# A change to a kernel

A Trainium2 kernel in raw Bass. Each change is traced through the code before it is run; then its result is given, and at the end why.

## The inputs

From the reference program:

~~~python
D_MODEL = 1024
BATCH = 1
SEQ = 1024
DEPTH = 1
GRID_W = 64
CTX_LEN = 256
N_MIXERS = 3
HY_ORDER = 2
HY_FILTER_WIDTH = 64
HY_EMB_DIM = 33
HY_INNER_MLPS = 2
HY_DECAY_TARGET = 1e-2
HY_SHORT_DECAY_PCT = 0.3
HY_LONG_DECAY_PCT = 1.5
RW_HEAD_DIM = 64
RW_HEADS = D_MODEL // RW_HEAD_DIM
RW_DECAY_LORA = max(32, int(round(1.8 * D_MODEL ** 0.5 / 32)) * 32)
RW_A_LORA = max(32, int(round(1.8 * D_MODEL ** 0.5 / 32)) * 32)
RW_GATE_LORA = max(32, int(round(0.6 * D_MODEL ** 0.8 / 32)) * 32)
RW_GN_EPS = 64e-5
FN_GROUPS = 8
FN_GROUP_DIM = D_MODEL // FN_GROUPS
N_EXPERTS = 16
EC_CAPACITY = 2
D_FF_EXPERT = 2 * D_MODEL
LN_EPS = 1e-5
ADALN_EPS = 1e-6
DEEPNORM_ALPHA = (2 * DEPTH) ** 0.25
DEEPNORM_BETA = (8 * DEPTH) ** -0.25
F32 = jnp.float32
CHUNK = 64
CONV_W = 5
POOL_WINDOWS = (2, 4, 8, 16)
POOL_DIM = D_MODEL // 4
POOL_GROUP = POOL_DIM // len(POOL_WINDOWS)
SSD_DIM = 3 * D_MODEL // 8
SSD_HEAD_DIM = 64
SSD_HEADS = SSD_DIM // SSD_HEAD_DIM
SSD_GROUPS = 2
def setup_inputs(seed=0):
    out = dict(first_inputs(seed))
    for name, value in second_inputs(seed + 1).items():
        if name != "x":
            out[name + "_2"] = value
    return out
def setup_inputs(seed=0):
    import zlib
    import numpy as np
    out = dict(_drawn_inputs(seed))
    spreads = {}
    factors = {'hy_b_in': 2.868,
     'hy_conv_b': 3.181,
     'hy_f_freq': 8.0,
     'hy_b_out': 3.708,
     'ctx_2': 4.204,
     'c_ctx_2': 6.07,
     'norm1_g_2': 3.027,
     'norm2_g_2': 5.609,
     'pool_scale_2': 7.371,
     'ssd_conv_b_2': 8.0,
     'ssd_d_2': 200.0,
     'ssd_norm_g_2': 5.367,
     'gdn_norm_g_2': 8.0}
    for name, (base, spread) in spreads.items():
        noise = np.random.default_rng([zlib.crc32(name.encode()), seed]).standard_normal(out[name].shape)
        drawn = base * np.exp(spread * noise) if base else spread * noise
        out[name] = __import__('jax').numpy.asarray(drawn.astype(out[name].dtype))
    for name, factor in factors.items():
        out[name] = (out[name] * factor).astype(out[name].dtype)
    return out
~~~

## The kernel

This version passes the check below. Parts that the changes do not touch are left out, as marked.

~~~python
import math
from collections import namedtuple
from contextlib import ExitStack
import concourse.bass as bass
import numpy as np
from concourse import mybir
F32 = mybir.dt.float32
U32 = mybir.dt.uint32
ALU = mybir.AluOpType
ACT = mybir.ActivationFunctionType
AX_X = mybir.AxisListType.X
ds = bass.ds
P = 128
D = 1024
KT = D // P
T = 1024
TT = T // P
BANK = 512
HALF = T // BANK
GRID_W = 64
ROWS = T // GRID_W
CTX = 256
# ... lines 23 to 30 left out
KINDS = 3
Q = 256
NQ = D // Q
# ... lines 34 to 40 left out
EW = 512
# ... lines 42 to 45 left out
COLS = {}
def _place_columns():
    at = 0
# ... lines 49 to 52 left out
        COLS[name] = (at, n)
# ... lines 54 to 59 left out
def signals(nc, stage, names, pool_dma=""):
    sems = {n: nc.alloc_semaphore(f"{stage}_{n}") for n in names.split()}
    OPEN_SIGNALS.extend(sems.values())
    sems.update({n: nc.alloc_semaphore(f"{stage}_{n}") for n in pool_dma.split()})
    return namedtuple("Signals", sems)(*sems.values())
# ... lines 65 to 70 left out
class Steps:
    def __init__(self, engine, sem):
        self.engine, self.sem, self.base, self.n = engine, sem, 0, 0
    def did(self, instruction):
        instruction.then_inc(self.sem, 1)
        self.n += 1
        return self.n
    def wait(self, n=None):
        self.engine.wait_ge(self.sem, self.base + (self.n if n is None else n))
    def link(self, instruction):
        self.did(instruction)
        self.wait()
MV_COLS = 4 * BANK
MV_SLOT_K = 2
MV_SLOTS = KT // MV_SLOT_K
MV_GROUPS = 6
MOD_GROUPS = 3
ROW_BANK, COL_BANK = 6, 7
ADA_AT = 64
LATE_ROW_BANK, LATE_COL_BANK, LATE_COL_AT = 1, 0, 256
GROUPS_IN, GROUPS_LATE = (1, 2, 5), (3, 4)
def mod_columns(m, group):
    return m.ps[:, COL_BANK, 16 * group:16 * group + 16].rearrange("p (j b) -> p b j", b=4)
def ada_columns(m, group, bank=COL_BANK, at=ADA_AT):
    return m.ps[:, bank, at + 32 * group:at + 32 * group + 32].rearrange("p (j b c) -> p b j c", b=4, c=2)
def mod_weights(m, group, kp):
    name, first = ("mod_w", group) if group < MOD_GROUPS else ("ada_w", group - MOD_GROUPS)
    return m.dram[name][:, kp * MV_SLOT_K:(kp + 1) * MV_SLOT_K, first * MV_COLS:(first + 1) * MV_COLS]
def matvec(nc, m, lhs, k, w, bank=ROW_BANK):
    for j in range(4):
        last = nc.tensor.matmul(m.ps[32 * j:32 * j + 32, bank, :], lhs[:, k, :], w[:, j * BANK:(j + 1) * BANK],
                                start=(k == 0), stop=(k == KT - 1))
    return last
def rows_to_columns(nc, m, rows, group, bank=COL_BANK, at=ADA_AT):
# ... lines 105 to 110 left out
        last = nc.tensor.matmul(out, rows[:, b * P:(b + 1) * P], rhs, start=True, stop=True)
    return last
def load_input_chunk(sp, m, kind, c):
    at = kind * D + c * BANK
    sp.dma_start(m.w_in[:, c], m.dram["hy_w_in"][:, :, at:at + BANK]).then_inc((m.ahead.w0, m.ahead.w1)[c], 16)
def filter_weights(m):
    early = m.dft[:].rearrange("p n u f -> p (n u f)")
    return early[:, 4 * TT * Q:4 * TT * Q + 4 * Q].rearrange("p (s d c) -> p s d c", s=2, d=2)
def load_filter(sp, m, j):
# ... lines 120 to 127 stand in the diff
    ready = (s.w0, s.w1, s.w2, s.w3)
    x_in = (s.x0, s.x1, s.x2, s.x3, s.x4, s.x5, s.x6, s.x7)
    hT = m.hT
    dead = (hT[:].rearrange("p k t -> p (k t)"), m.dft[:].rearrange("p n u f -> p (n u f)"))
    slot_at = lambda j: dead[j // 2][:, (j % 2) * MV_SLOT_K * MV_COLS:(j % 2 + 1) * MV_SLOT_K * MV_COLS].rearrange("p (k n) -> p k n", n=MV_COLS)
# ... lines 133 to 149 left out
    ):
# ... lines 151 to 155 left out
        def _(sp):
            sp.dma_start(m.cols[:], m.dram["cols"]).then_inc(s.params, 16)
# ... lines 158 to 160 left out
            sp.dma_start(pos_cols[:], m.dram["pos"][:, 0, BANK:D]).then_inc(s.x0, 16)
            for t in range(TT):
                sp.dma_start(m.X[:, t, :], m.dram["x"][:, t, :]).then_inc(x_in[t], 16)
                sp.dma_start(pos_rows[:, t, :], m.dram["pos"][:, t, 0:BANK]).then_inc(x_in[t], 16)
            sp.dma_start(m.ident[:], m.dram["ident"]).then_inc(s.ident, 16)
            for slot in range(MV_SLOTS):
                sp.dma_start(slot_at(slot), m.dram["mod_w"][:, slot * MV_SLOT_K:(slot + 1) * MV_SLOT_K, 0:MV_COLS]
# ... lines 168 to 173 stand in the diff
        def _(act):
            act.wait_ge(s.params, 64)
            nc.scalar.activation(m.lhs_mod[:], m.cols[:, c_at:c_at + KT].unsqueeze(2).broadcast_to([P, KT, 32]), ACT.Silu
                                 ).then_inc(s.silu, 1)
            nc.scalar.activation(m.lhs_ada[:].rearrange("p k (r c) -> p k r c", c=2),
                                 m.cols[:, c2_at:c2_at + 2 * KT].rearrange("p (k c) -> p k c", c=2).unsqueeze(2)
                                 .broadcast_to([P, KT, 16, 2]), ACT.Silu)
            act.wait_ge(s.freq, 2)
            freq = m.cols[:, COLS["f_freq"][0]:COLS["f_freq"][0] + 1]
            for layer in range(3):
                act.wait_ge(s.mlp_mm, layer + 1)
                nc.scalar.activation(arg[:], mlp_ps, ACT.Identity, bias=fb[:, layer:layer + 1], scale=freq).then_inc(s.mlp_raw, 1)
# ... lines 186 to 198 left out
            for g in [*range(KT), *range(BY_ACT, 2 * KT)]:
                k, h = g % KT, g // KT
                act.wait_ge(s.hT_mm, g + 1)
                nc.scalar.activation(hT[:, k, h * BANK:(h + 1) * BANK], m.ps[:, g % T_BANKS, :], ACT.Identity,
                                     bias=m.mod[:, k:k + 1], scale=m.mod[:, KT + k:KT + k + 1]).then_inc(s.hT0, 1)
        @block.tensor
        def _(pe):
# ... lines 206 to 214 left out
            def turned(g):
                k, h = g % KT, g // KT
                if g == 0:
                    pe.wait_ge(s.ident, 16)
# ... lines 219 to 241 left out
        def _(v):
            st = Steps(v, s.vec)
            freq = m.cols[:, COLS["f_freq"][0]:COLS["f_freq"][0] + 1]
            nc.vector.memset(m.ones[:], 1.0).then_inc(s.vec, 1)
            st.n += 1
            v.wait_ge(s.params, 64)
            for at, name in ((0, "f_b1"), (1, "f_b2")):
                first, n = COLS[name]
                nc.vector.tensor_scalar(fb[:, at:at + n], m.cols[:, first:first + n], freq, None, ALU.mult).then_inc(s.freq, 1)
# ... lines 251 to 257 left out
            def arrive(t):
# ... lines 259 to 263 left out
                st.wait()
                st.did(nc.vector.bn_aggr(mv[:, t, :], mom[:, t, :, :].rearrange("p a b -> p (a b)")))
            def spread(h):
                st.wait()
# ... lines 268 to 291 left out
            for t in range(H, TT):
                nc.vector.tensor_scalar(m.X[:, t, :], m.X[:, t, :], mv[:, t, 0:1], rstd[:, t:t + 1], ALU.subtract, ALU.mult
                                        ).then_inc(s.xhat, 1)
            v.wait_ge(s.mod, 2)
            for g in range(KT, BY_ACT):
                k = g - KT
                v.wait_ge(s.hT_mm, g + 1)
# ... lines 299 to 310 stand in the diff
        nc.sbuf_tensor("h_larger", [P, TT, Q], F32) as hab,
# ... lines 312 to 400 stand in the diff
            def filter_pair(g):
                j, r = g // 4, g % 4
                pe.wait_ge(s.w3pq, 2 * j + 2)
                if g:
                    pe.wait_ge(s.gen_read, 2 * g)
                for a in range(2):
                    rows = slice(a * FW, (a + 1) * FW)
                    last = nc.tensor.matmul(m.ps[:, GEN_BANK + a, :], m.featT[rows, r::4],
                                            w3pq[rows].rearrange("p d c -> p (d c)"), start=True, stop=True)
                last.then_inc(s.gen_mm, 1)
            def norms(j):
                pe.wait_ge(s.sums, j + 1)
                if j:
                    pe.wait_ge(s.taps, j)
                nc.tensor.matmul(m.ps[0:1, COL_BANK, ROW_AT:ROW_AT + Q], m.ones[:, 0:1], hsum[:, j % 2, :], start=True, stop=True)
                for c in range(2):
                    at = NORM_AT + 2 * j + c
# ... lines 418 to 485 stand in the diff
                nc.vector.tensor_tensor(w3pq[:, 1, :], w3[:, j % 2, 0, :], w3[:, j % 2, 1, :], ALU.subtract).then_inc(s.w3pq, 1)
# ... lines 487 to 507 stand in the diff
            def direct(j, st):
                b = j % 2
                v.wait_ge(s.norm_mm, j + 1)
                v.wait_ge(bias_in[b], 16 * (j // 2 + 1))
                st.link(nc.vector.tensor_tensor(first[:, 1, :], m.ps[0:1, COL_BANK, ROW_AT:ROW_AT + Q], bias[:, b, :], ALU.mult))
                nc.vector.tensor_tensor(taps[0:1, b, 0, 0, :], taps[0:1, b, 0, 0, :], first[:, 1, :], ALU.add).then_inc(s.taps, 1)
            def scaled_taps(st):
                sums = m.ps[:, COL_BANK, NORM_AT:NORM_AT + 2 * KT].rearrange("p (o k) -> p o k", o=2)
                v.wait_ge(s.norm_mm, N_IT)
                st.link(nc.vector.tensor_scalar(vt[:, 3, :], sums[:, 0, :], float(T) * T, None, ALU.mult))
                st.link(nc.vector.tensor_tensor(vt[:, 3, :], sums[:, 1, :], vt[:, 3, :], ALU.mult))
                st.link(nc.vector.reciprocal(vt[:, 4, :], vt[:, 3, :]))
                last = (KINDS - 1) * KT
                for j in range(3):
# ... lines 522 to 565 stand in the diff
            st.did(nc.vector.tensor_tensor(m.mod[:, 16:N_MOD], m.ps[:, COL_BANK, 16:N_MOD], b, ALU.add))
            ada = m.ps[:, COL_BANK, ADA_AT + 64:ADA_AT + 2 * N_MOD].rearrange("p (n c) -> p c n", c=2)
            bias2 = m.cols[:, COLS["ada_b"][0] + 32:COLS["ada_b"][0] + N_MOD]
            for c in range(2):
                st.did(nc.vector.tensor_tensor(m.ada[:, c, 32:N_MOD], ada[:, c, :], bias2, ALU.add))
            st.wait()
# ... lines 572 to 574 left out
            part = m.ada[:, 0, 4 * KT:5 * KT]
            st.did(nc.vector.scalar_tensor_tensor(part, part, 1.0, g, ALU.add, ALU.mult))
def long_conv_stage(nc, m):
    s = signals(nc, "conv", "z0 z1 z2 taps1 mm copied k_free z_free y inv_mm inv_read vec tr_mm turned turned_odd", "stored")
    N_IT = 2 * NQ
# ... lines 580 to 584 left out
    with (
        nc.sbuf_tensor("k_sums", [P, U, 5, 2, Q], F32) as kc,
        nc.sbuf_tensor("class_pairs", [P, 4, 2, Q], F32) as s1,
# ... lines 588 to 590 left out
    ):
        half_of = lambda buffer, h: buffer[:, 4 * h:4 * h + 4, :].rearrange("p k n -> p (k n)")
        z, x, early_taps = m.conv_buffers
# ... lines 594 to 597 left out
        ahead = m.conv_ahead
# ... lines 599 to 611 left out
        def seq(slot):
            return m.dram["seq"][slot]
        @block.sync
        def _(sp):
            def load_taps(i):
                sp.dma_start(pq[i % 2], m.dram["taps"][i]).then_inc(taps_in[i % 2], 16)
            def load_z(i):
                sp.wait_ge(s.mm, z_unit(i - 1, 1) + 4)
                if i < NQ:
                    sp.wait_ge(m.seq_stored[i % 2], (NQ + i // 2 + 1) * 16)
# ... lines 622 to 644 left out
        def _(pe):
            def sums(n, half, u, terms):
# ... lines 647 to 683 left out
            def turn(g):
                q, par = g // 4, g % 2
                if q < NQ - 1:
                    pe.wait_ge(out_in[q], 16)
                else:
                    pe.wait_ge(s.inv_read, 4 * (N_IT - 1) + 2 * par + 2)
                if g < RING:
                    pe.wait_ge(s.copied, k_unit(N_IT - 1, 1) + 5)
                elif by_vector(g - RING):
                    pe.wait_ge(s.turned_odd, by_vector(g - RING))
                else:
                    pe.wait_ge(s.turned, by_scalar(g - RING))
                for j in range(4):
                    last = nc.tensor.transpose(m.ps[:, g % RING, j * P:(j + 1) * P],
                                               out_of[q][:, 4 * par + j, (g // 2 % 2) * P:(g // 2 % 2 + 1) * P], m.ident[:])
                last.then_inc(s.tr_mm, 1)
# ... lines 700 to 828 left out
def gate_row(nc, m, s, gate, out, bank, by=1.0):
# ... lines 830 to 846 left out
LEFT, RIGHT = slice(0, HN), slice(HN, EW)
# ... lines 848 to 850 left out
    for kind, w in enumerate((gate, up)):
        sp.dma_start(to[:, a, kind * HK:(kind + 1) * HK, :], w[:, a:KT:2, cols]).then_inc(sem, 16)
def mixer_out_stage(nc, m, name, deep, gate, scale, shift, d_router, d_gate, d_up):
# ... lines 854 to 859 left out
    with (
# ... lines 861 to 864 left out
        nc.sbuf_tensor(f"{name}_bias", [P, D], F32) as bias,
# ... lines 866 to 879 left out
    ):
# ... lines 881 to 893 left out
        hT = m.mixT
# ... lines 895 to 947 left out
        def _(pe):
# ... lines 949 to 961 left out
            def late(n):
                order, kp = n // MV_SLOTS, n % MV_SLOTS
# ... lines 964 to 1022 left out
        def _(act):
# ... lines 1024 to 1030 left out
            def turned(g):
                h, k = g // KT, g % KT
                act.wait_ge(s.tr_mm, g + 1)
                nc.scalar.activation(hT[:, k, h * BANK:(h + 1) * BANK], m.ps[:, 2 + g % 4, :], ACT.Identity,
                                     bias=shift[:, k:k + 1], scale=scale[:, k:k + 1]).then_inc(s.hT, 1)
# ... lines 1036 to 1203 left out
    cols = input_weights(q)
    sp.dma_start(m.w_in2[:, q % 2, :, 0:cols.stop - cols.start], m.dram["w_in2"][:, :, cols]
                 ).then_inc((m.ahead.w0, m.ahead.w1)[q % 2], 16)
def experts_stage(nc, m, name, d_gate, d_up, d_down, nf, scale, shift, gate, by=1.0, before_next=False):
    EU = 2
    FU = EU * nf
    N = E * nf
    TURNS = E // EU
    PRODUCTS, COPIES, SUMS = 7, 3, 4
    spent = [sem for sem in m.signals if sem not in m.first_raw]
    if before_next:
        m.ahead = signals(nc, "ahead_in", "ctx w0 w1")
# ... lines 1216 to 1219 left out
    with (
        nc.sbuf_tensor(f"{name}_wsums", [P, 3, 2 * HK, HN], F32) as wsum,
# ... lines 1222 to 1224 left out
        nc.sbuf_tensor(f"{name}_xsums", [P, 2, 4, HK, HT], F32) as xs,
# ... lines 1226 to 1327 left out
            def product(bank, at, tokens, weights):
                for k in range(HK):
                    for kind, out in ((0, LOW), (1, HIGH)):
                        last = nc.tensor.matmul(m.ps[out, bank, at], tokens(k), weights(kind * HK + k),
                                                start=(k == 0), stop=(k == HK - 1))
                last.then_inc(s.p_mm, 1)
# ... lines 1334 to 1535 left out
def final_norm_stage(nc, m, name):
    s = signals(nc, name, "a0 a1 a2 a3 a4 a5 a6 a7 params eps square std inv done stored")
    arrived = (s.a0, s.a1, s.a2, s.a3, s.a4, s.a5, s.a6, s.a7)
    with (
        nc.sbuf_tensor(f"{name}_g", [P, D], F32) as g,
        nc.sbuf_tensor(f"{name}_squares", [P, 2, D], F32) as sq,
        nc.sbuf_tensor(f"{name}_eps", [P, 1], F32) as eps,
# ... lines 1543 to 1578 left out
PAD = CONV // 2
TA = T + CTX
# ... lines 1581 to 1588 left out
CONV_T = XBC_T + QKV_T
# ... lines 1590 to 1622 left out
        ctx, ring = m.ctx, m.w_in2
# ... lines 1624 to 1630 left out
        w_in, stored = (m.ahead.w0, m.ahead.w1), (s.st0, s.st1)
# ... lines 1632 to 1678 left out
            def product(g, q, at, width, first, n):
                if g >= 6:
                    pe.wait_ge(s.p_read, g - 5)
                if g == CONV_T + 6:
                    pe.wait_ge(s.small, 1)
                for k in range(KT):
                    last = nc.tensor.matmul(m.ps[0:width, g % 6, 0:n], ring[:, q % 2, k, at:at + width],
                                            hT[:, k, first:first + n], start=(k == 0), stop=(k == KT - 1))
                last.then_inc(s.p_mm, 1)
# ... lines 1688 to 1920 left out
        order = ([8, 9] + list(range(TT)), [9, 8] + list(range(TT))[::-1])
# ... lines 1922 to 2205 left out
Q_SCALE = float(HD) ** -0.5
def gdn_prep_stage(nc, m, t):
# ... lines 2208 to 2213 left out
    NS = NP_ * 2 * PAIRS
# ... lines 2215 to 2217 left out
    with (
        nc.sbuf_tensor("gdn_v", [P, PAIRS, TP], F32) as vc,
        nc.sbuf_tensor("gdn_steps", [P, 2, 2 * PAIRS], F32) as steps,
        nc.sbuf_tensor("gdn_eps", [P, 2], F32) as eps,
# ... lines 2222 to 2380 left out
        self.c, self.par = c, c % 2
    def at(self, k, j=0):
# ... lines 2383 to 2385 left out
def gdn_stage(nc, m, t):
# ... lines 2387 to 2412 left out
    ):
        NV = PAIRS * HD
        bank = lambda d, j, at=0: m.ps[:, 4 * d + j, at:at + NV].rearrange("p (k c) -> p k c", k=PAIRS)
# ... lines 2416 to 2419 left out
        first = lambda d: bank(d, 0)
        second = lambda d: bank(d, 0, NV)
        product, change, front = (lambda d: bank(d, 1)), (lambda d: bank(d, 2)), (lambda d: bank(d, 3))
# ... lines 2423 to 2657 left out
        def _(v):
# ... lines 2659 to 2744 left out
            for c in range(N_STEPS + 1):
                n = Step(c) if c < N_STEPS else None
                before = Step(c - 1) if c else None
# ... lines 2748 to 2851 left out
def constant_tables():
# ... lines 2853 to 2866 left out
    window = np.exp(-t01[:, None] * np.abs(deltas)[None, :])
# ... lines 2868 to 2870 left out
    ahead, back = [], []
    for r in range(4):
        turn = 2 * np.pi * (((4 * f + r)[:, None] * (2 * f + 1)[None, :]) % (4 * T)) / (4 * T)
# ... lines 2874 to 2919 left out
def layout(a):
# ... lines 2921 to 2943 left out
    pool_at, z_at, xbc_at, dt_at, qkv_at, gate_at, a_at, b_at, end = (0, 256, 640, 1536, 1548, 2700, 3084, 3096, 3108)
# ... lines 2945 to 2954 left out
        at = (g % 2) * 64
# ... lines 2956 to 2962 left out
def release(nc, m, spent):
    for sem in spent:
        nc.release_semaphore(sem)
        m.signals.remove(sem)
def two_block_kernel(nc, dram):
    m = Things()
    m.dram, m.signals = dram, OPEN_SIGNALS
    part = lambda j, c=None: slice(j * KT, (j + 1) * KT)
    by_expert = lambda w: w.rearrange("e (k p) n -> e p k n", p=P)
    m.ps = nc.alloc_psum_tensor("banks", [P, 8, BANK], F32)
    m.dram["seq"] = nc.dram_tensor("d_seq", [5 * NQ, P, TT, Q], F32).ap()
    m.dram["taps"] = nc.dram_tensor("d_taps", [2 * NQ, P, 2, TT, Q], F32).ap()
# ... lines 2975 to 2981 left out
        nc.sbuf_tensor("cols", [P, N_COLS], F32) as m.cols,
        nc.sbuf_tensor("ident", [P, P], F32) as m.ident,
# ... lines 2984 to 2989 left out
    ):
        m.lhs_ada = first_block.enter_context(nc.sbuf_tensor("silu_c2", [P, KT, 32], F32, side="right"))
        with ExitStack() as later:
            m.X = later.enter_context(nc.sbuf_tensor("x_block1", [P, TT, D], F32))
            first_mix = ExitStack()
            with (
                nc.sbuf_tensor("feat_t", [P, T // 2], F32, side="right") as m.featT,
                nc.sbuf_tensor("dft", [P, 18, 2, 2 * P], F32, side="right") as m.dft,
            ):
                with (
# ... lines 3000 to 3009 stand in the diff
                m.mixT = first_mix.enter_context(nc.sbuf_tensor("mix1", [P, KT, T], F32))
                first_weights = ExitStack()
                m.w_out = first_weights.enter_context(nc.sbuf_tensor("w_out1", [P, KT, D], F32))
                m.ahead = signals(nc, "ahead1", "w0 w1")
                long_conv_stage(nc, m)
            mixer_out_stage(nc, m, "out1", True, m.mod[:, part(2)], m.mod[:, part(4)], m.mod[:, part(3)], m.dram["router"],
# ... lines 3016 to 3039 left out
            with nc.sbuf_tensor("w_out2", [P, KT, D], F32, side="right") as m.w_out:
                mixer_gdn(nc, m)
                m.X = later.enter_context(nc.sbuf_tensor("x_block2", [P, TT, D], F32))
# ... lines 3043 to 3051 left out
    dram = {name[2:]: nc.dram_tensor(name, a.shape, F32, kind="ExternalInput").ap() for name, a in arrays.items()}
# ... lines 3053 to 3056 left out
~~~

## The check

Each version is built for the chip and then run in the instruction-level simulator with its race detector on. The run must end, and the outputs must be finite and agree with the reference within bounds. A version can fail by a data race, a semaphore race, a deadlock, NaN or inf, wrong values, a read of memory that it has not written, or a refusal by the build. The simulator fills memory that was never written with NaN and refuses most reads of bytes that still belong to an earlier tile.

## Change 1, to the kernel above

~~~diff
--- before.py
+++ after.py
@@ -120,8 +120,9 @@
     b, w3 = j % 2, filter_weights(m)
     for a in range(2):
         sp.dma_start(w3[a * FW:(a + 1) * FW, b], m.dram["f_w3"][:, :, j * Q:(j + 1) * Q]).then_inc((m.ahead.w3_0, m.ahead.w3_1)[b], 16)
-    sp.dma_start(m.window[:, b], m.dram["window"][j % NQ]).then_inc((m.ahead.win0, m.ahead.win1)[b], 16)
     sp.dma_start(m.f_bias[:, b, :], m.dram["f_bias"][:, j * Q:(j + 1) * Q]).then_inc((m.ahead.direct0, m.ahead.direct1)[b], 16)
+def load_window(sp, m, j):
+    sp.dma_start(m.window[:], m.dram["window"][j % NQ]).then_inc(m.ahead.win, 16)
 def setup_stage(nc, m):
     s = signals(nc, "setup", "params ident x0 x1 x2 x3 x4 x5 x6 x7 w0 w1 w2 w3 silu freq mlp_mm mlp_raw mlp_arg mlp_sin vec var std inv xhat "
                              "row_mm row col_mm mod hT_mm hT0 hT1")
@@ -168,6 +169,7 @@
                              ).then_inc(ready[slot], 16)
             load_input_chunk(sp, m, 0, 0)
             load_filter(sp, m, 0)
+            load_window(sp, m, 0)
             load_input_chunk(sp, m, 0, 1)
             load_filter(sp, m, 1)
         @block.scalar
@@ -299,12 +301,11 @@
                 nc.vector.tensor_scalar(hT[:, k, BANK:T], m.ps[:, g % T_BANKS, :], m.mod[:, KT + k:KT + k + 1], m.mod[:, k:k + 1],
                                         ALU.mult, ALU.add).then_inc(s.hT1, 1)
 def hyena_in_stage(nc, m):
-    s = signals(nc, "in", "tables u_mm u_ready conv tr_mm staged pads bias vec mv0 mv1 mv_mm mv_row mv_col mods "
-                            "w3pq gen_mm gen_read pair sums norm_mm taps", "stored0 stored1 kept0 kept1")
+    s = signals(nc, "in", "tables u_mm first_kept third_kept bias_diff c11 q z_sum w c22 u_ready0 u_ready1 conv tr_mm staged pads vec mv0 mv1 mv_mm mv_row mv_col mods "
+                            "token_sums w_sums w3pq gen_mm gen_read pair sums norm_mm taps", "stored0 stored1 kept0 kept1")
     with (
         nc.sbuf_tensor("u_padded", [P, 2, T + 2], F32) as ub,
         nc.sbuf_tensor("u_conv", [P, 2, T], F32) as uc,
-        nc.sbuf_tensor("bias_now", [P, KT], F32) as bias_now,
         nc.sbuf_tensor("u_staged", [P, 2, TT, Q], F32) as stage,
         nc.sbuf_tensor("mod_row2", [P, BANK], F32) as mv_rows,
         nc.sbuf_tensor("f_w3_sum_diff", [P, 2, Q], F32) as w3pq,
@@ -312,89 +313,134 @@
         nc.sbuf_tensor("h_sums", [P, 2, Q], F32) as hsum,
         nc.sbuf_tensor("first_tap", [1, 2, Q], F32) as first,
         nc.sbuf_tensor("v_taps", [P, 5, KT], F32) as vt,
+        nc.sbuf_tensor("token_diff", [P, KT // 2, BANK], F32) as t3,
+        nc.sbuf_tensor("w_diff", [P, KT // 2, P], F32) as s3,
+        nc.sbuf_tensor("bias_diff", [P, KINDS * KT // 2], F32) as bias_diff,
         nc.Block() as block,
     ):
         N_IT = 2 * NQ
         NORM_AT, ROW_AT = 192, 256
         GEN_BANK = 2
+        KH = KT // 2
         hT, ring, win, bias, ahead = m.hT, m.w_in, m.window, m.f_bias, m.ahead
-        w3_in, win_in, bias_in = (ahead.w3_0, ahead.w3_1), (ahead.win0, ahead.win1), (ahead.direct0, ahead.direct1)
+        w3_in, bias_in = (ahead.w3_0, ahead.w3_1), (ahead.direct0, ahead.direct1)
         kept = (s.kept0, s.kept1)
         early = m.dft[:].rearrange("p n u f -> p (n u f)")
         taps = early[:, 0:4 * TT * Q].rearrange("p (s d t c) -> p s d t c", s=2, d=2, t=TT)
         w3 = filter_weights(m)
         MT = KT
-        UNITS = KINDS * MT
+        PAIRS_IN = KINDS * MT // 2
         ready = (ahead.w0, ahead.w1)
         m.seq_stored = stored = (s.stored0, s.stored1)
         in_x = lambda t, n: m.X[:, t:t + n, :].rearrange("p t d -> p (t d)")
         m.conv_buffers = (in_x(0, 2).rearrange("p (t c) -> p t c", c=Q), in_x(2, 2).rearrange("p (t c) -> p t c", c=Q),
                           in_x(4, 4).rearrange("p (d t c) -> p d t c", d=2, c=Q))
+        b11, b12, b21, b22 = (hT[:, a * KH:(a + 1) * KH, h * BANK:(h + 1) * BANK] for a in range(2) for h in range(2))
+        t2 = in_x(4, 2).rearrange("p (k n) -> p k n", n=BANK)
+        t4 = in_x(6, 2).rearrange("p (k n) -> p k n", n=BANK)
+        t1 = b12
+        def a_part(n, i, a):
+            c, at = n // 2 % 2, (2 * (n % 2) + i) * P
+            return ring[:, c, a * KH:(a + 1) * KH, at:at + P]
+        P1, P2, P6, P7, P5, P3, P4 = range(7)
+        done = lambda n, product: 7 * n + product + 1
+        SUM_BANKS, TURN_BANK = (0, 1, 5), 4
+        bank_of = lambda n, product: SUM_BANKS[(7 * n + product) % 3]
+        u_part = lambda i, h: ub[:, i, 1 + h * BANK:1 + (h + 1) * BANK]
         mv_in = (s.mv0, s.mv1)
-        mv_ring = m.X[:].rearrange("p t d -> p (t d)").rearrange("p (s k n) -> p s k n", s=2, k=MV_SLOT_K)
-        N_SLOTS = len(GROUPS_IN) * MV_SLOTS
-        slot_of = lambda unit: unit - 1 if 1 <= unit <= N_SLOTS else None
+        mv_ring = in_x(0, 4).rearrange("p (s n) -> p s n", s=2)
+        N_SLOTS = len(GROUPS_IN) * KT
+        slots_of = lambda n, part: [x for x in (4 * n + 2 * part, 4 * n + 2 * part + 1) if x < N_SLOTS]
         @block.sync
         def _(sp):
             def load_mv(n):
-                sp.dma_start(mv_ring[:, n % 2], mod_weights(m, GROUPS_IN[n // MV_SLOTS], n % MV_SLOTS)).then_inc(mv_in[n % 2], 16)
+                group, k = GROUPS_IN[n // KT], n % KT
+                name, at = ("mod_w", group) if group < MOD_GROUPS else ("ada_w", group - MOD_GROUPS)
+                sp.dma_start(mv_ring[:, n % 2], m.dram[name][:, k, at * MV_COLS:(at + 1) * MV_COLS]).then_inc(mv_in[n % 2], 16)
+            def next_mv(n, part):
+                for x in slots_of(n, part):
+                    if x + 2 < N_SLOTS:
+                        sp.wait_ge(s.mv_mm, x + 1)
+                        load_mv(x + 2)
             load_mv(0)
             load_mv(1)
-            for unit in range(UNITS):
-                kind, mt = unit // MT, unit % MT
-                if 2 <= unit <= 2 * N_IT and unit % 2 == 0:
-                    j = unit // 2 - 1
+            for n in range(PAIRS_IN):
+                next_mv(n, 0)
+                next_mv(n, 1)
+                if 1 <= n <= N_IT:
+                    j = n - 1
                     sp.wait_ge(s.taps, j + 1)
                     sp.dma_start(m.dram["taps"][j], taps[:, j % 2]).then_inc(kept[j % 2], 16)
                     if j + 2 < N_IT:
                         load_filter(sp, m, j + 2)
-                if unit == 2 * N_IT + 1:
+                if n + 1 < N_IT:
+                    sp.wait_ge(s.gen_read, 8 * (n + 1))
+                    load_window(sp, m, n + 1)
+                if n == N_IT:
                     for b in range(2):
                         sp.wait_ge(kept[b], NQ * 16)
                     sp.dma_start(m.dft[:], m.dram["dft"]).then_inc(s.tables, 16)
-                if mt % 4 == 3 and kind + 1 < KINDS:
-                    sp.wait_ge(s.u_mm, 2 * unit + 2)
-                    load_input_chunk(sp, m, kind + 1, mt // 4)
-                n = slot_of(unit)
-                if n is not None and n + 2 < N_SLOTS:
-                    sp.wait_ge(s.mv_mm, n + 1)
-                    load_mv(n + 2)
+                kind, c = n // 4, n // 2 % 2
+                if n % 2 == 1 and kind + 1 < KINDS:
+                    sp.wait_ge(s.u_mm, 7 * (n + 1))
+                    load_input_chunk(sp, m, kind + 1, c)
+            z, x, early_taps = m.conv_buffers
+            sp.wait_ge(s.mv_mm, N_SLOTS)
             sp.wait_ge(m.seq_stored[0], (2 * (NQ // 2) + 1) * 16)
-            z, x, early_taps = m.conv_buffers
             sp.dma_start(z, m.dram["seq"][2 * NQ]).then_inc(m.conv_ahead.z, 16)
+            sp.dma_start(x, m.dram["seq"][0]).then_inc(m.conv_ahead.x, 16)
+            sp.wait_ge(s.u_mm, 7 * PAIRS_IN)
             sp.dma_start(early_taps, m.dram["taps"][0]).then_inc(m.conv_ahead.taps0, 16)
-            sp.dma_start(x, m.dram["seq"][0]).then_inc(m.conv_ahead.x, 16)
             sp.wait_ge(s.tables, 16)
         @block.gpsimd
         def _(pool):
-            with pool.Fori(0, KINDS) as kind:
-                for q in range(NQ):
-                    pool.wait_ge(s.staged, kind * (2 * MT) + 4 * (q + 1))
-                    pool.dma_start(m.dram["seq"][ds(kind * NQ + q, 1)].rearrange("a p t c -> (a p) t c"),
-                                   stage[:, q % 2]).then_inc(stored[q % 2], 16)
+            def weight_sums(n):
+                kind, c = n // 4, n // 2 % 2
+                a11, a12, a21, a22 = (a_part(n, i, a) for i in range(2) for a in range(2))
+                if n % 2 == 0:
+                    pool.wait_ge(ready[c], (kind + 1) * 16)
+                if n:
+                    pool.wait_ge(s.u_mm, done(n - 1, P7))
+                nc.gpsimd.tensor_tensor(s3[:], a11, a21, ALU.subtract).then_inc(s.w_sums, 1)
+                pool.wait_ge(s.w_sums, 4 * n + 1)
+                nc.gpsimd.tensor_tensor(a21, a21, a22, ALU.add).then_inc(s.w_sums, 1)
+                pool.wait_ge(s.w_sums, 4 * n + 2)
+                pool.wait_ge(s.u_mm, done(n, P1))
+                nc.gpsimd.tensor_tensor(a11, a21, a11, ALU.subtract).then_inc(s.w_sums, 1)
+                pool.wait_ge(s.w_sums, 4 * n + 3)
+                pool.wait_ge(s.u_mm, done(n, P2))
+                nc.gpsimd.tensor_tensor(a12, a12, a11, ALU.subtract).then_inc(s.w_sums, 1)
+            def store(n):
+                pool.wait_ge(s.staged, 4 * (n + 1))
+                pool.dma_start(m.dram["seq"][n], stage[:, n % 2]).then_inc(stored[n % 2], 16)
+            for n in range(PAIRS_IN):
+                weight_sums(n)
+                pool.wait_ge(s.third_kept, n + 1)
+                pool.wait_ge(s.q, n + 1)
+                nc.gpsimd.tensor_tensor(u_part(1, 0), u_part(1, 0), u_part(0, 1), ALU.add).then_inc(s.z_sum, 1)
+                if n:
+                    store(n - 1)
+            store(PAIRS_IN - 1)
         @block.tensor
         def _(pe):
-            def turn(unit):
-                mt = unit % MT
+            def turn(n, i, par):
+                unit = 2 * n + i
+                g = 2 * unit + par
                 pe.wait_ge(s.conv, unit + 1)
-                for par in range(2):
-                    n = 2 * unit + par
-                    if n >= 2:
-                        pe.wait_ge(s.staged, n - 1)
-                    for j in range(4):
-                        last = nc.tensor.transpose(
-                            m.ps[:, 4 + par, j * P:(j + 1) * P],
-                            uc[:, mt % 2, 4 * P * (j % 2) + 2 * par + j // 2:4 * P * (j % 2 + 1):4], m.ident[:])
-                    last.then_inc(s.tr_mm, 1)
-            def matvec_slot(n):
-                order, kp = n // MV_SLOTS, n % MV_SLOTS
-                pe.wait_ge(mv_in[n % 2], (n // 2 + 1) * 16)
-                if kp == 0 and order:
+                if g:
+                    pe.wait_ge(s.staged, g)
+                for j in range(4):
+                    last = nc.tensor.transpose(
+                        m.ps[:, TURN_BANK, j * P:(j + 1) * P],
+                        uc[:, i, 4 * P * (j % 2) + 2 * par + j // 2:4 * P * (j % 2 + 1):4], m.ident[:])
+                last.then_inc(s.tr_mm, 1)
+            def matvec_slot(x):
+                order, k = x // KT, x % KT
+                pe.wait_ge(mv_in[x % 2], (x // 2 + 1) * 16)
+                if k == 0 and order:
                     pe.wait_ge(s.mv_row, order)
                 lhs = m.lhs_mod if GROUPS_IN[order] < MOD_GROUPS else m.lhs_ada
-                for j in range(MV_SLOT_K):
-                    last = matvec(nc, m, lhs, kp * MV_SLOT_K + j, mv_ring[:, n % 2, j, :])
-                last.then_inc(s.mv_mm, 1)
+                matvec(nc, m, lhs, k, mv_ring[:, x % 2]).then_inc(s.mv_mm, 1)
             def matvec_columns(order):
                 pe.wait_ge(s.mv_row, order + 1)
                 rows_to_columns(nc, m, mv_rows, GROUPS_IN[order]).then_inc(s.mv_col, 1)
@@ -418,68 +464,109 @@
                     last = nc.tensor.matmul(m.ps[:, COL_BANK, at:at + 1], hsum[:, j % 2, c * P:(c + 1) * P], m.ones[:, 0:1],
                                             start=True, stop=True)
                 last.then_inc(s.norm_mm, 1)
-            for unit in range(UNITS):
-                kind, mt = unit // MT, unit % MT
-                c = mt // 4
-                if mt % 4 == 0:
-                    pe.wait_ge(ready[c], (kind + 1) * 16)
-                for h in range(HALF):
-                    g = 2 * unit + h
-                    if g >= 2:
-                        pe.wait_ge(s.u_ready, g - 1)
-                    for k in range(KT):
-                        last = nc.tensor.matmul(m.ps[:, g % 2, :], ring[:, c, k, (mt % 4) * P:(mt % 4 + 1) * P],
-                                                hT[:, k, h * BANK:(h + 1) * BANK], start=(k == 0), stop=(k == KT - 1))
-                    last.then_inc(s.u_mm, 1)
-                    if g < 4 * N_IT:
-                        filter_pair(g)
-                    if h == 1 and 2 <= unit <= 2 * N_IT and unit % 2 == 0:
-                        norms(unit // 2 - 1)
-                if unit:
-                    turn(unit - 1)
-                n = slot_of(unit)
-                if n is not None:
-                    matvec_slot(n)
-                before = slot_of(unit - 1)
-                if before is not None and before % MV_SLOTS == MV_SLOTS - 1:
-                    matvec_columns(before // MV_SLOTS)
-            turn(UNITS - 1)
+            def product(n, which, w, x):
+                for k in range(KH):
+                    last = nc.tensor.matmul(m.ps[:, bank_of(n, which), :], w[:, k, :], x[:, k, :], start=(k == 0), stop=(k == KH - 1))
+                last.then_inc(s.u_mm, 1)
+            for n in range(PAIRS_IN):
+                a11, a12, a21, a22 = (a_part(n, i, a) for i in range(2) for a in range(2))
+                if n % 2 == 0:
+                    pe.wait_ge(ready[n // 2 % 2], (n // 4 + 1) * 16)
+                if n:
+                    pe.wait_ge(s.w, n)
+                    pe.wait_ge(s.c22, n)
+                product(n, P1, a11, b11)
+                if n:
+                    pe.wait_ge(s.u_ready0, n)
+                product(n, P2, a12, b21)
+                if n < N_IT:
+                    filter_pair(4 * n)
+                for x in slots_of(n, 0):
+                    matvec_slot(x)
+                if n == 0:
+                    pe.wait_ge(s.token_sums, 2)
+                pe.wait_ge(s.w_sums, 4 * n + 3)
+                if n:
+                    pe.wait_ge(s.u_ready1, n)
+                product(n, P6, a11, t2)
+                if n < N_IT:
+                    filter_pair(4 * n + 1)
+                if n:
+                    turn(n - 1, 0, 0)
+                pe.wait_ge(s.first_kept, n + 1)
+                product(n, P7, s3, t3)
+                if n:
+                    turn(n - 1, 0, 1)
+                if n == 0:
+                    pe.wait_ge(s.token_sums, 4)
+                pe.wait_ge(s.c11, n + 1)
+                product(n, P5, a21, t1)
+                if n:
+                    turn(n - 1, 1, 0)
+                before = 4 * n - 1
+                if 0 <= before < N_SLOTS and before % KT == KT - 1:
+                    pe.wait_ge(s.taps, n - 1)
+                    matvec_columns(before // KT)
+                if 1 <= n <= N_IT:
+                    norms(n - 1)
+                if n < N_IT:
+                    filter_pair(4 * n + 2)
+                for x in slots_of(n, 1):
+                    matvec_slot(x)
+                pe.wait_ge(s.w_sums, 4 * n + 4)
+                pe.wait_ge(s.q, n + 1)
+                product(n, P3, a12, b22)
+                if n:
+                    turn(n - 1, 1, 1)
+                if n < N_IT:
+                    filter_pair(4 * n + 3)
+                pe.wait_ge(s.third_kept, n + 1)
+                product(n, P4, a22, t4)
+            for i in range(2):
+                for par in range(2):
+                    turn(PAIRS_IN - 1, i, par)
         @block.scalar
         def _(act):
-            act.wait_ge(s.pads, 2)
-            for unit in range(UNITS):
-                kind, mt = unit // MT, unit % MT
-                if mt == 0:
-                    act.wait_ge(s.bias, kind + 1)
-                if unit >= 2:
-                    act.wait_ge(s.conv, unit - 1)
-                for h in range(HALF):
-                    g = 2 * unit + h
-                    act.wait_ge(s.u_mm, g + 1)
-                    nc.scalar.activation(ub[:, mt % 2, 1 + h * BANK:1 + (h + 1) * BANK], m.ps[:, g % 2, :],
-                                         ACT.Identity, bias=bias_now[:, mt:mt + 1]
-                                         ).then_inc(s.u_ready, 1)
-                n = slot_of(unit)
-                if n is not None and n % MV_SLOTS == MV_SLOTS - 1:
-                    act.wait_ge(s.mv_mm, n + 1)
-                    if n >= MV_SLOTS:
-                        act.wait_ge(s.mv_col, n // MV_SLOTS)
+            b_at = COLS["b_in"][0]
+            act.wait_ge(s.bias_diff, 1)
+            for n in range(PAIRS_IN):
+                act.wait_ge(s.u_mm, done(n, P1))
+                if n:
+                    act.wait_ge(s.conv, 2 * n - 1)
+                nc.scalar.activation(u_part(0, 1), m.ps[:, bank_of(n, P1), :], ACT.Identity,
+                                     bias=m.cols[:, b_at + 2 * n:b_at + 2 * n + 1]).then_inc(s.first_kept, 1)
+                act.wait_ge(s.u_mm, done(n, P7))
+                if n:
+                    act.wait_ge(s.conv, 2 * n)
+                nc.scalar.activation(u_part(1, 0), m.ps[:, bank_of(n, P7), :], ACT.Identity,
+                                     bias=bias_diff[:, n:n + 1]).then_inc(s.third_kept, 1)
+                if slots_of(n, 1) and slots_of(n, 1)[-1] % KT == KT - 1:
+                    order = slots_of(n, 1)[-1] // KT
+                    act.wait_ge(s.mv_mm, (order + 1) * KT)
+                    if order:
+                        act.wait_ge(s.mv_col, order)
                     nc.scalar.copy(mv_rows[:], m.ps[:, ROW_BANK, :]).then_inc(s.mv_row, 1)
         @block.vector
         def _(v):
+            w_at, b_at = COLS["conv_w"][0], COLS["conv_b"][0]
+            nc.vector.tensor_tensor(t3[:], b22, b12, ALU.subtract).then_inc(s.token_sums, 1)
             nc.vector.memset(ub[:, :, 0:1], 0.0).then_inc(s.pads, 1)
             nc.vector.memset(ub[:, :, T + 1:T + 2], 0.0).then_inc(s.pads, 1)
-            w_at, b_at = COLS["conv_w"][0], COLS["conv_b"][0]
-            def collect(unit):
-                kind, mt = unit // MT, unit % MT
-                n = kind * NQ + mt // 2
-                if mt % 2 == 0 and n >= 2:
+            v.wait_ge(s.token_sums, 1)
+            nc.vector.tensor_tensor(t2, t3[:], b11, ALU.add).then_inc(s.token_sums, 1)
+            v.wait_ge(s.token_sums, 2)
+            nc.vector.tensor_tensor(t1, b12, b11, ALU.subtract).then_inc(s.token_sums, 1)
+            nc.vector.tensor_tensor(t4, b21, t2, ALU.subtract).then_inc(s.token_sums, 1)
+            in_at = COLS["b_in"][0]
+            nc.vector.tensor_tensor(bias_diff[:], m.cols[:, in_at + 1:in_at + KINDS * KT:2], m.cols[:, in_at:in_at + KINDS * KT:2],
+                                    ALU.subtract).then_inc(s.bias_diff, 1)
+            def collect(n, i, par):
+                if i == 0 and par == 0 and n >= 2:
                     v.wait_ge(stored[n % 2], n // 2 * 16)
-                for par in range(2):
-                    v.wait_ge(s.tr_mm, 2 * unit + par + 1)
-                    nc.vector.tensor_copy(
-                        stage[:, n % 2, 4 * par:4 * par + 4, (mt % 2) * P:(mt % 2 + 1) * P],
-                        m.ps[:, 4 + par, :].rearrange("p (j c) -> p j c", c=P)).then_inc(s.staged, 1)
+                v.wait_ge(s.tr_mm, 4 * n + 2 * i + par + 1)
+                nc.vector.tensor_copy(
+                    stage[:, n % 2, 4 * par:4 * par + 4, i * P:(i + 1) * P],
+                    m.ps[:, TURN_BANK, :].rearrange("p (j c) -> p j c", c=P)).then_inc(s.staged, 1)
             def sum_diff(j):
                 v.wait_ge(w3_in[j % 2], 32 * (j // 2 + 1))
                 nc.vector.tensor_tensor(w3pq[:, 0, :], w3[:, j % 2, 0, :], w3[:, j % 2, 1, :], ALU.add).then_inc(s.w3pq, 1)
@@ -487,21 +574,26 @@
             def windowed(g):
                 j, r = g // 4, g % 4
                 if r == 0:
-                    v.wait_ge(win_in[j % 2], 16 * (j // 2 + 1))
+                    v.wait_ge(ahead.win, 16 * (j + 1))
                     if j >= 2:
                         v.wait_ge(kept[j % 2], 16 * (j // 2))
                 v.wait_ge(s.gen_mm, g + 1)
                 for a in range(2):
                     nc.vector.tensor_tensor(taps[:, j % 2, :, 2 * r + a, :], m.ps[:, GEN_BANK + a, :].rearrange("p (d c) -> p d c", d=2),
-                                            win[:, j % 2, 2 * r + a, :].unsqueeze(1).broadcast_to([P, 2, Q]), ALU.mult
+                                            win[:, 2 * r + a, :].unsqueeze(1).broadcast_to([P, 2, Q]), ALU.mult
                                             ).then_inc(s.gen_read, 1)
+            def larger(j, st):
+                b = j % 2
+                v.wait_ge(s.gen_read, 8 * j + 8)
+                if j:
+                    v.wait_ge(s.sums, j)
+                st.link(nc.vector.tensor_tensor(first[:, 0, :], taps[0:1, b, 0, 0, :], taps[0:1, b, 1, 0, :], ALU.add))
+                st.link(nc.vector.tensor_scalar(taps[0:1, b, :, 0, :], first[:, 0:1, :].broadcast_to([1, 2, Q]), 0.5, None, ALU.mult))
+                st.did(nc.vector.tensor_reduce(hab[:], taps[:, b].rearrange("p d t c -> p t c d"), AX_X, ALU.max,
+                                               apply_absolute_value=True))
             def magnitudes(j, st):
                 b = j % 2
-                v.wait_ge(s.gen_read, 8 * j + 8)
-                st.link(nc.vector.tensor_tensor(first[:, 0, :], taps[0:1, b, 0, 0, :], taps[0:1, b, 1, 0, :], ALU.add))
-                st.link(nc.vector.tensor_scalar(taps[0:1, b, :, 0, :], first[:, 0:1, :].broadcast_to([1, 2, Q]), 0.5, None, ALU.mult))
-                st.link(nc.vector.tensor_reduce(hab[:], taps[:, b].rearrange("p d t c -> p t c d"), AX_X, ALU.max,
-                                                apply_absolute_value=True))
+                st.wait()
                 if j >= 2:
                     v.wait_ge(s.norm_mm, j - 1)
                 nc.vector.tensor_reduce(hsum[:, b, :], hab[:].rearrange("p t c -> p c t"), AX_X, ALU.add).then_inc(s.sums, 1)
@@ -522,44 +614,83 @@
                     at = w_at + j * KINDS * KT + last
                     st.did(nc.vector.tensor_tensor(vt[:, j, :], m.cols[:, at:at + KT], vt[:, 4, :], ALU.mult))
                 st.link(nc.vector.tensor_tensor(vt[:, 3, :], m.cols[:, b_at + last:b_at + last + KT], vt[:, 4, :], ALU.mult))
-            gen = Steps(v, s.pair)
-            sum_diff(0)
-            for unit in range(UNITS):
+            def added(n, product, out, kept):
+                v.wait_ge(s.u_mm, done(n, product))
+                return nc.vector.tensor_tensor(out, m.ps[:, bank_of(n, product), :], kept, ALU.add)
+            def convolve(n, i):
+                unit = 2 * n + i
                 kind, mt = unit // MT, unit % MT
-                if mt == 0:
-                    v.wait_ge(s.u_ready, 2 * unit)
-                    at = kind * MT + COLS["b_in"][0]
-                    nc.vector.tensor_scalar(bias_now[:], m.cols[:, at:at + MT], 1.0, None, ALU.mult).then_inc(s.bias, 1)
-                if unit < 2 * N_IT:
-                    windowed(2 * unit)
-                    windowed(2 * unit + 1)
-                if unit % 2 == 1 and unit // 2 + 1 < N_IT:
-                    sum_diff(unit // 2 + 1)
-                if 2 <= unit <= 2 * N_IT and unit % 2 == 0:
-                    direct(unit // 2 - 1, gen)
-                if unit == 2 * N_IT:
-                    scaled_taps(gen)
                 if kind == KINDS - 1:
                     tap = lambda j: vt[:, j, mt:mt + 1]
                     tap_bias = vt[:, 3, mt:mt + 1]
                 else:
-                    tap = lambda j: m.cols[:, w_at + j * KINDS * KT + kind * MT + mt:w_at + j * KINDS * KT + kind * MT + mt + 1]
-                    tap_bias = m.cols[:, b_at + kind * MT + mt:b_at + kind * MT + mt + 1]
-                x = ub[:, mt % 2]
-                o = uc[:, mt % 2, :]
-                v.wait_ge(s.u_ready, 2 * unit + 2)
-                if unit >= 2:
+                    tap = lambda j: m.cols[:, w_at + j * KINDS * KT + unit:w_at + j * KINDS * KT + unit + 1]
+                    tap_bias = m.cols[:, b_at + unit:b_at + unit + 1]
+                x = ub[:, i]
+                o = uc[:, i, :]
+                if i == 0:
+                    v.wait_ge(s.c11, n + 1)
+                    v.wait_ge(s.u_ready0, n + 1)
+                else:
+                    v.wait_ge(s.c22, n + 1)
+                    v.wait_ge(s.u_ready1, n + 1)
+                if n:
                     v.wait_ge(s.tr_mm, 2 * unit - 2)
                 nc.vector.tensor_scalar(o, x[:, 1:T + 1], tap(1), tap_bias, ALU.mult, ALU.add).then_inc(s.vec, 1)
                 v.wait_ge(s.vec, 2 * unit + 1)
                 nc.vector.scalar_tensor_tensor(o, x[:, 0:T], tap(0), o, ALU.mult, ALU.add).then_inc(s.vec, 1)
                 v.wait_ge(s.vec, 2 * unit + 2)
                 nc.vector.scalar_tensor_tensor(o, x[:, 2:T + 2], tap(2), o, ALU.mult, ALU.add).then_inc(s.conv, 1)
-                if unit:
-                    collect(unit - 1)
-                if unit % 2 == 1 and unit < 2 * N_IT:
-                    magnitudes(unit // 2, gen)
-            collect(UNITS - 1)
+            gen = Steps(v, s.pair)
+            sum_diff(0)
+            v.wait_ge(s.pads, 2)
+            for n in range(PAIRS_IN):
+                v.wait_ge(s.first_kept, n + 1)
+                if n:
+                    v.wait_ge(s.conv, 2 * n - 1)
+                added(n, P2, u_part(0, 0), u_part(0, 1)).then_inc(s.c11, 1)
+                if n < N_IT:
+                    windowed(4 * n)
+                if 1 <= n <= N_IT:
+                    larger(n - 1, gen)
+                v.wait_ge(s.c11, n + 1)
+                added(n, P6, u_part(0, 1), u_part(0, 1)).then_inc(s.q, 1)
+                if n < N_IT:
+                    windowed(4 * n + 1)
+                if n:
+                    collect(n - 1, 0, 0)
+                if 1 <= n <= N_IT:
+                    magnitudes(n - 1, gen)
+                if n:
+                    collect(n - 1, 0, 1)
+                v.wait_ge(s.z_sum, n + 1)
+                if n:
+                    v.wait_ge(s.conv, 2 * n)
+                added(n, P5, u_part(1, 1), u_part(1, 0)).then_inc(s.c22, 1)
+                added(n, P5, u_part(0, 1), u_part(0, 1)).then_inc(s.w, 1)
+                if n:
+                    collect(n - 1, 1, 0)
+                if n < N_IT:
+                    windowed(4 * n + 2)
+                if 1 <= n <= N_IT:
+                    direct(n - 1, gen)
+                if n == N_IT:
+                    scaled_taps(gen)
+                v.wait_ge(s.w, n + 1)
+                added(n, P3, u_part(0, 1), u_part(0, 1)).then_inc(s.u_ready0, 1)
+                if n:
+                    collect(n - 1, 1, 1)
+                if n < N_IT:
+                    windowed(4 * n + 3)
+                if n + 1 < N_IT:
+                    sum_diff(n + 1)
+                convolve(n, 0)
+                v.wait_ge(s.c22, n + 1)
+                added(n, P4, u_part(1, 0), u_part(1, 0)).then_inc(s.u_ready1, 1)
+                convolve(n, 1)
+            for i in range(2):
+                for par in range(2):
+                    collect(PAIRS_IN - 1, i, par)
             st = Steps(v, s.mods)
             v.wait_ge(s.mv_col, len(GROUPS_IN))
             b = m.cols[:, COLS["mod_b"][0] + 16:COLS["mod_b"][0] + N_MOD]
@@ -3000,10 +3131,10 @@
                     nc.sbuf_tensor("silu_c", [P, KT, 32], F32) as m.lhs_mod,
                     nc.sbuf_tensor("hT", [P, KT, T], F32) as m.hT,
                     nc.sbuf_tensor("w_in_ring", [P, 2, KT, BANK], F32) as m.w_in,
-                    nc.sbuf_tensor("window", [P, 2, TT, Q], F32) as m.window,
+                    nc.sbuf_tensor("window", [P, TT, Q], F32) as m.window,
                     nc.sbuf_tensor("bias_row", [1, 2, Q], F32) as m.f_bias,
                 ):
-                    m.ahead = signals(nc, "ahead0", "w0 w1 w3_0 w3_1 win0 win1 direct0 direct1")
+                    m.ahead = signals(nc, "ahead0", "w0 w1 w3_0 w3_1 win direct0 direct1")
                     m.conv_ahead = signals(nc, "conv_ahead", "z x taps0")
                     setup_stage(nc, m)
                     hyena_in_stage(nc, m)
~~~

### Trace

1. Hunks in order.
 - `load_filter` loses the window load. New `load_window` fills `m.window[:]` on `m.ahead.win`. Setup loads window 0.
 - `hyena_in_stage` gets new semaphores. `bias_now` goes; `t3`, `s3`, `bias_diff` arrive. Names `b11..b22`, `t1`, `t2`, `t4`, `a_part`, `bank_of`, `u_part` are defined. `mv_ring` shrinks to X tiles 0-3, one k per slot, 24 slots.
 - SP, Pool, PE, ACT and Vector loops run over 12 pairs, with seven products per pair. Banks are 0, 1, 5 for products, 2-3 for filters, 4 for turns, 6 and 7 as before.
 - `larger` is split from `magnitudes`. `window` is halved and `win0 win1` become `win`.

2. Algebra. Pool makes `s3 = a11 - a21`, `a21 += a22` (S1), `a11 = a21 - a11` (S2), `a12 -= a11` (S4). Vector makes t3 = b22-b12, t2 = t3+b11, t1 = b12-b11, t4 = b21-t2. Then P1+P2 is C11; P1+P6 is U2; U2+P7 is U3; U3+P5 is C22; U2+P5+P3 is C12; U3+P4 is C21, since t4 already carries the negated sign. Biases: row 0 gets `b_at + 2 * n`; row 1 gets `bias_diff` (b1-b0) plus the b0 inside `u_part(0, 1)`, giving b1. The odd/even slices have 12 entries each, matching `[P, 12]`. `a_part` with n=5: c=0, columns from 256; old units 10, 11 had mt 2, 3, the same columns.

3. Do the PSUM products collide? The position is 7n+product, modulo 3, so each product needs the reader of the one three earlier.
 - P1(n) follows P5(n-1), read twice by Vector: `s.w, n` and `s.c22, n`.
 - P2 follows P3: `u_ready0`. P6 follows P4: `u_ready1`. P7 follows P1: `first_kept`.
 - P5 follows P2: `c11`. P3 follows P6: `q`. P4 follows P7: `third_kept`.
 All seven are waited on, and issue order equals numbering, so `done` counts 7n+p+1 correctly.

4. Are weights overwritten early? Pool rewrites `a11` only after `done(n, P1)`, and `a12` only after `done(n, P2)`. `a21` is an operand of P5 alone, after it becomes S1. `s3` is rewritten after `done(n - 1, P7)`. The adds wait on their own predecessors through `w_sums` 4n+1, +2, +3. PE waits 4n+3 before P6, which covers P7 and P5, and 4n+4 before P3. SP reloads a chunk after `s.u_mm, 7 * (n + 1)`; P3's wait carries Pool's last write into that count.

5. Is `b12` overwritten while wanted? t3 reads it; `token_sums` reaches 1 before t2, and Vector waits for 2 before writing t1. PE waits 2 before P6 and 4 before P5. P4 uses t4 after that. Products use only b11, b21, b22 unchanged.

6. `ub` hazards. ACT writes `u_part(0, 1)` after conv 2n-1, and `u_part(1, 0)` after conv 2n. c11 waits `first_kept`; q waits c11. Pool's z_sum waits `third_kept` and q. Vector waits z_sum before rewriting `u_part(0, 1)`, and c22 waits conv 2n. `u_ready1` waits c22, whose instruction reads the same half. `convolve(n, 0)` follows `u_ready0`. Pads are waited on (2) before the loop. Every overlap has a wait.

7. Turns share one bank, 4. `turn` waits `staged` g and `collect` waits tr_mm 4n+2i+par+1. For n=1, turn(0,0,1) needs staged 1, produced by collect(0,0,0), after `windowed(5)`; PE issued filter_pair(5) before turn(0,0,0), so no cycle. turn(0,1,0) needs staged 2, after `magnitudes(0)`, which needs no PE for j<2; for later j it needs norm_mm j-1, from an earlier trip. turn(0,1,1) needs staged 3, after P5's reads. `convolve` waits tr_mm 2·unit-2, covering the previous pair's turns.

8. Could the filter chain deadlock? Vector's `direct(n-1)` needs norms(n-1), which waits sums n. `magnitudes(n-1)` precedes Vector's z_sum wait. PE reaches norms after P5 and turn(1,0), satisfied by steps 3 and 7. filter_pair(4n+2) needs gen_read 8n+4, given by `windowed(4n + 1)`. SP at trip n waits mv_mm up to 4n+4, then taps n, then gen_read 8n+8, all of trip n. It then loads window n+1, first read in trip n+1. Filter n+1 is loaded after taps n, which precedes `sum_diff(n + 1)`. At n=0 filter 1 is already from setup.

9. Single `win`: load n+1 is issued after gen_read 8(n+1), which follows the wait for 16(n+1), so two loads never overlap. Slot loads: x+2 after mv_mm x+1 on alternate semaphores. Slots 4n+2, 4n+3 come from x=4n, 4n+1 in the same trip, ahead of their use.

10. Bank 7: could `matvec_columns` write while Vector reads? It runs at n=2, 4, 6 after `pe.wait_ge(s.taps, n - 1)`, set when direct(n-2) ends. norms(n-1) follows on the same engine, and direct(n-1) waits for norm_mm n. `scaled_taps` at n=8 waits norm_mm 8; no PE write to bank 7 follows. Bank 6: slot k=0 of an order waits mv_row, and ACT's copy waits (order+1)·8 and mv_col. ACT blocks at n=1 for mv_mm 8, which needs nothing later from ACT.

11. `larger` and `magnitudes`: `st.did` on the hab reduction then `st.wait()`; the next `larger` waits `s.sums, j` before reusing hab. taps parity differs from `windowed(4n)`, which waits kept.

12. X aliases. mv_ring occupies tiles 0-3; t2 and t4 tiles 4-7. z and x loads wait mv_mm 24 and stored[0] of 5·16, the fifth even store (n=8). early_taps waits u_mm 84, the end of P4(11). Pool's static stores use seq[n], stage n%2; totals are six per semaphore, fitting the later `NQ + i // 2 + 1`. Store(n-1) waits staged 4n in trip n, after Pool's z_sum, so Pool does not block Vector.

13. Space. X, hT and w_in: 98304 B; dft 36864; featT 2048; window 8192; bias row 2048; two silu tiles 2048: 149504. Stage: 8208+8192+16384+2048+2048+8192+2048+2048+160+8192+2048+48 = 59616. Sum 209120 of 212992 B (about 208 KiB). `ident` adds 512; `cols` and the tensors on the omitted lines have sizes not printed, so the exact total cannot be formed. The net growth is 2064 B; a refusal is possible but no printed line shows one.

14. Operand legality: Pool touches only SBUF; each `added` has one PSUM input and fp32 output; matmuls write 512 columns in one bank with four accumulations.

15. Weighing: no race, cycle or wrong term appears. The riskiest access is P1(n) entering the bank that Vector reads twice for P5, closed by `pe.wait_ge(s.w, n)` and `pe.wait_ge(s.c22, n)`. The remaining doubt is the SBUF total. The forecast is a pass.

Verdict before the run: it passes the check (chance of passing: 84 in 100).

### Result

The version passed the check. It also gave the right result on a Trainium2 chip.

## Why change 1 passed

A near version failed with a data race:

~~~text
PsumBankConflict: PSUM bank conflict (core 0): DVE READ(banks) and the earlier PE WRITE(banks) both use PSUM bank 7, partitions 0-31, and nothing orders them: the earlier instruction is PE instruction #289 and engine DVE is only synchronized with PE instructions through #278.
Prior Instruction I-985 :  PE Matmult out=[dt.float32@banks_set+3602:[[4096, 128], [4, 4]]] in=[dt.float32@ident_set:[[128, 128], [32, 4]], dt.float32@mod_row2_set+256:[[512, 128], [1, 128]]] start_tensor_calc=True stop_tensor_calc=True tile_size=(128, 128) tile_position=(0, 0) 
[cut]
~~~

From that version to this one:

~~~diff
--- before.py
+++ after.py
@@ -504,4 +504,8 @@
                 if n:
                     turn(n - 1, 1, 0)
+                before = 4 * n - 1
+                if 0 <= before < N_SLOTS and before % KT == KT - 1:
+                    pe.wait_ge(s.taps, n - 1)
+                    matvec_columns(before // KT)
                 if 1 <= n <= N_IT:
                     norms(n - 1)
@@ -510,7 +514,4 @@
                 for x in slots_of(n, 1):
                     matvec_slot(x)
-                before = 4 * n - 1
-                if 0 <= before < N_SLOTS and before % KT == KT - 1:
-                    matvec_columns(before // KT)
                 pe.wait_ge(s.w_sums, 4 * n + 4)
                 pe.wait_ge(s.q, n + 1)
~~~

The near version broke at bank 7, `COL_BANK`, shared by `rows_to_columns`, `norms` and the Vector reads in `direct`.

In the near version `matvec_columns` stood after `norms(n - 1)`. So `norm_mm`, the only PE count `direct(n - 1)` waits for on that bank, said nothing about those writes. The message fits. The earlier PE instruction reads `mod_row2_set+256` and writes `banks_set+3602`. Bank 7 starts at 3584, leaving 18, which is group 1, b=2. Group 1 is order 0, due at n=2. The reader is only "DVE READ(banks)"; partitions 0-31 make `direct(1)` likely. DVE was synchronized only through PE #278, the write being #289.

Here the write sits between two orders. `pe.wait_ge(s.taps, n - 1)` holds it until `direct(n - 2)` has finished reading. `norms(n - 1)` comes later on PE, so `v.wait_ge(s.norm_mm, j + 1)` covers the write too: the PSUM page says TensorE matmuls complete in program order. No cycle arises, because Vector reaches `direct(n - 2)` in trip n-1.

The deciding rule is the message's, for a bank and partitions with no order. The Trainium skill's PSUM page agrees: two engines on one bank and quadrant at once collide, whichever columns they use.

The trace in hindsight. The forecast was right. Step 10 decided it: it named the trips n=2, 4, 6, the wait `pe.wait_ge(s.taps, n - 1)`, and the fact that `norms(n-1)` follows on PE while `direct(n-1)` waits for norm_mm n. The second is the order that the near version lacked; the first it had already, among others through `pe.wait_ge(s.taps, j)` inside `norms(n - 1)`, and the explicit wait states it again now that the write stands before `norms`. Step 15 put the most risk elsewhere, on P1 entering the bank read twice for P5; that access is indeed closed by the `s.w` and `s.c22` waits, but the near version broke at bank 7.

Step 13 rested partly on left-out lines: its 209120 B recounts correctly, but the size of `cols`, `N_COLS`, is not printed. The pass settles that the tensors fit. The stated chip run also settles that the result is right there.

To carry over. When a change moves PE writes into a PSUM bank that Vector also reads, check both sides: a wait for the previous read before the write, and a count that Vector awaits, raised by that write or by a later matmul on PE, even if the columns differ.
